# Transformer block: two causal attention families, memory cross-attention and gated feed-forward

A Trainium2 kernel in raw Bass, and a series of changes to it. Each change is traced through the code, then its result is given.

The kernel runs two families of eight causal attention heads, an attention over memory rows and a gated feed-forward, with every engine following its own hand-ordered stream. Weight slabs are loaded by the sync engine, the scalar engine copies each into `w_hi`, the vector engine forms `w_lo`, and the tensor engine's `product` combines the high and low halves. `plan_banks` gives every PSUM result a bank and a turn number; `claim` waits for the previous turn's `bank_free`, and the readers wait for `bank_full` and `bank_hi`. Within a head loop the four compute engines work on scores, probability transposes and values of neighbouring heads, with latent or memory projections fitted into three slots per head. Semaphore counts such as `w_hi_done`, `rstd_ready` and `sq_added` order the remaining traffic between engines.

## The inputs

The reference program's inputs, by name, type and shape:

~~~text
x: float32 [1, 512, 1024]
mem: float32 [1, 256, 1024]
mix_norm_g: float32 [1, 1024]
w_in: float32 [1, 1024, 2216]
cq_norm_g: float32 [1, 384]
ckv_norm_g: float32 [1, 256]
w_uq: float32 [1, 384, 768]
w_ukv: float32 [1, 256, 1024]
forget_bias: float32 [1, 8]
mla_out_g: float32 [1, 512]
fox_out_g: float32 [1, 512]
w_out: float32 [1, 1024, 1024]
mem_q_norm_g: float32 [1, 1024]
mem_kv_norm_g: float32 [1, 1024]
w_mq: float32 [1, 1024, 512]
w_mkv: float32 [1, 1024, 1024]
w_mo: float32 [1, 512, 1024]
ffn_norm_g: float32 [1, 1024]
w_gate: float32 [1, 1024, 2816]
w_up: float32 [1, 1024, 2816]
w_down: float32 [1, 2816, 1024]
final_norm_g: float32 [1024]
~~~

## The kernel

This version passes the check below. Parts that the changes do not touch are left out, as marked.

~~~python
from contextlib import ExitStack
import numpy as np
import concourse.bass as bass
from concourse import mybir
F32 = mybir.dt.float32
F32R = mybir.dt.float32r
BF16 = mybir.dt.bfloat16
ALU = mybir.AluOpType
ACT = mybir.ActivationFunctionType
AX = mybir.AxisListType
P = 128
D = 1024
SEQ = 512
MEM = 256
NT = SEQ // P
NM = MEM // P
KD = D // P
NH = 8
HD = 64
ROPE = 32
QK = HD + ROPE
Q_LORA = 384
KV_LORA = 256
CQ, CKV = Q_LORA // P, KV_LORA // P
H_MEM = 4
MEM_HD = 128
D_FF = 2816
NF = D_FF // P
HALF = 512
EPS = 1e-6
SLOT = 1024
TILE_ORDER = (3, 2, 0, 1)
RAW = 3
SPLIT = 2
MLA_SCALE = float(QK) ** -0.5
FOX_SCALE = float(HD) ** -0.5
MEM_SCALE = float(MEM_HD) ** -0.5
MASKED = 1e30
P_OFF = [0, 128, 384, 768]
P_COLS = 1280
NC_LAT = CQ + CKV
RF = ROPE + NH
MEMT_SLOT = (0, 5)
MEM_SQUARE_SLOT = 3
SLOTS = 3
def fitted(fam):
    plan = {}
    names, first = [("cT", c) for c in range(NC_LAT - 1)], 0
    if fam == 1:
        names, first = [("mk", h) for h in range(H_MEM)], 8 * SLOTS - 4 * H_MEM
        for m in range(NM):
            for half in range(2):
                plan[MEMT_SLOT[m] + half] = (("memT", m, half), 3)
    room, n = 8 * SLOTS - first, 4 * len(names)
    plan.update({first + q * room // n: (names[q // 4], q % 4) for q in range(n)})
    return plan
C_CQ, C_CKV, C_ROPE, C_QF, C_KF, C_VF, C_F = 0, 384, 640, 672, 1184, 1696, 2208
MEM_STEPS = ([("mq", 0), ("mq", 1), ("MS", 0), ("mq", 2), ("MPT", 0), ("MS", 1), ("mq", 3), ("MPV", 0), ("MPT", 1),
              ("MS", 2), ("MPV", 1), ("mo", 0, 0, 0), ("mo", 0, 0, 1), ("MPT", 2), ("MS", 3), ("MPV", 2),
              ("mo", 0, 0, 2), ("mo", 0, 0, 3), ("MPT", 3), ("MPV", 3)]
             + [("mo", 0, 2, t) for t in range(NT)] + [("mo", 1, k, t) for t in range(NT) for k in (0, 2)])
OUT_BANKS = [(4, 5, 7, 0), (1, 2, 3, 6)] * 2
class Banks:
    def __init__(self):
        self.turns = [0] * 8
        self.hi_turns = [0] * 8
        self.use = {}
    def add(self, key, bank, split=False):
        self.turns[bank] += 1
        if split:
            self.hi_turns[bank] += 1
        self.use[key] = (bank, self.turns[bank], self.hi_turns[bank])
def plan_banks():
    bk = Banks()
    for t in range(NT):
        for half in range(2):
            bk.add(("xT", t, half), 2 * t + half, True)
    for t in range(NT):
        bk.add(("vf", t), t, True)
    bk.add(("rf",), 4)
    for t in range(NT):
        bk.add(("qf", t), 4 + t)
    bk.add(("rft",), 0)
    bk.add(("cum",), 0)
    for t in range(NT):
        bk.add(("kf", t), t)
    s_turn = [0]
    def attention(heads):
        first, last = heads[0], heads[-1]
        plan = fitted(first // NH)
        def scores(g, i):
            bk.add(("S", g, i), s_turn[0] % 2)
            if i == 2:
                bk.use[("S", g, 0)] = bk.use[("S", g, 2)]
            s_turn[0] += 1
        def transposed(g, part):
            bk.add(("PT", g, part), (2, 3, 6)[part], True)
        def qkt(g):
            bk.add(("QT", g), 4, True)
            bk.add(("KT", g), 5, True)
        def fit(g, slot):
            name, quarter = plan.get((g - first) * SLOTS + slot, (None, 0))
            if name and (quarter == 0 or name[0] == "memT"):
                bk.add(name, 7, True)
        qkt(first)
        for g in heads:
            scores(g, 3)
            scores(g, 2)
            fit(g, 0)
            if g > first + 1:
                bk.add(("PV", g - 2), 6, True)
            if g < last:
                qkt(g + 1)
            if g > first:
                transposed(g - 1, 0)
            scores(g, 1)
            fit(g, 1)
            if g > first:
                transposed(g - 1, 1)
                transposed(g - 1, 2)
            fit(g, 2)
        bk.add(("PV", last - 1), 6, True)
        if first == 0:
            bk.add(("cT", NC_LAT - 1), 7, True)
        else:
            for t in range(NT):
                bk.add(("out", 0, t), OUT_BANKS[0][t])
        for part in range(3):
            transposed(last, part)
        bk.add(("PV", last), 6, True)
    attention(list(range(NH)))
    bk.add(("cssq",), 7)
# ... lines 133 to 173 left out
def build(nc, a, out):
    use = plan_banks()
    with ExitStack() as ctx:
        def sb(name, shape, dt=F32):
            return ctx.enter_context(nc.sbuf_tensor(name, shape, dt))
        def sem(name):
            return ctx.enter_context(nc.semaphore(name))
# ... lines 181 to 208 left out
        NNORM = 4 + 4 + 4 + 8 + 2 + 4 + 4 + 4
# ... lines 210 to 235 left out
        def region(start, *dims):
            n = int(np.prod(dims))
            ap = arena[:, start:start + n]
            if len(dims) == 2:
                ap = ap.rearrange("p (a b) -> p a b", a=dims[0])
            return ap
# ... lines 242 to 256 left out
        bank = [ctx.enter_context(nc.psum_tensor(f"bank{i}", [P, HALF], F32)) for i in range(8)]
# ... lines 258 to 298 left out
        def rows(w):
            return w.rearrange("(k p) n -> p k n", p=P)
        slabs = []
        def slab(key, *pieces):
            slabs.append((key, pieces))
# ... lines 304 to 337 left out
        NS = len(slabs)
# ... lines 339 to 368 left out
        def slab_cols(n):
            return slabs[n][1][0][0] * slabs[n][1][0][1]
        def split_of(key, k, c0, c1):
            n = number[key]
            width = slabs[n][1][0][1]
            s = slice(k * width + c0, k * width + c1)
            return w_hi[:, n % SPLIT, s], w_lo[:, n % SPLIT, s]
        N_X, N_CQ, N_CKV, N_OUT, N_MEM, N_H1, N_H2, N_H3 = 0, 4, 8, 12, 20, 22, 26, 30
        def ssq_step(col):
            return col + 1 if col < N_CQ else col - 15
        def norm_step(col):
            if col < N_CQ:
                return col + 1
            steps = {N_CQ: 5, N_CKV: 6, N_MEM: 7, N_OUT: 8, N_MEM + 1: 9, N_OUT + 4: 10}
            return steps[col] if col in steps else col - 11
        XN_X, XN_MEM, XN_H1, XN_H2, XN_H3 = 0, 4, 8, 12, 16
        def score_col(i):
            return 3 * P if i == 0 else 0
        def squares_added(g):
            return 3 * (g // NH) + (g % NH) // 2
        block = ctx.enter_context(nc.Block())
        @block.sync
        def _(sp):
            def load_slab(n):
# ... lines 393 to 396 left out
                for kk, width, c0, c1, src in pieces:
                    dst = w_raw[:, slot, 0:kk * width].rearrange("p (k n) -> p k n", k=kk)[:, :, c0:c1]
                    if isinstance(src, tuple):
                        dst = dst[:, 4 * src[0]:4 * src[0] + 4, :]
                        src = src[1]
                    sp.dma_start(dst, src).then_inc(w_loaded[slot], 16)
            for t in range(NT):
                sp.dma_start(resid[:, t, :], a["x"][0, t * P:(t + 1) * P, :]).then_inc(x_loaded[t], 16)
# ... lines 405 to 410 left out
            sp.dma_start(g_out[:, 0:4], a["fox_out_g"][0].rearrange("(c p) -> p c", p=P),
                         allow_slow_non_contiguous=True).then_inc(consts_loaded, 16)
            sp.dma_start(g_out[:, 4:8], a["mla_out_g"][0].rearrange("(c p) -> p c", p=P),
                         allow_slow_non_contiguous=True).then_inc(consts_loaded, 16)
            for g, name, n in ((g_lat[:, 0:CQ], "cq_norm_g", CQ), (g_lat[:, CQ:], "ckv_norm_g", CKV)):
                sp.dma_start(g, a[name][0].rearrange("(c p) -> p c", p=P),
                             allow_slow_non_contiguous=True).then_inc(consts_loaded, 16)
            def load_mem(m):
                sp.dma_start(mem_row, a["mem"][0, m * P:(m + 1) * P, :]).then_inc(mem_loaded[m], 16)
            for n in range(RAW, number[("ukv", 0)]):
                load_slab(n)
# ... lines 422 to 424 left out
            for h in range(2):
                sp.dma_start(g_memkv[h], a["mem_kv_norm_g"].partition_broadcast(P)[:, 0, h * HALF:(h + 1) * HALF]
                             ).then_inc(mem_loaded[0], 16)
            for n in range(number[("ukv", 0)], number[("mk", 1)]):
                load_slab(n)
# ... lines 430 to 450 left out
        def _(pool):
# ... lines 452 to 464 left out
            chain = [5]
            def link(ins):
                chain[0] += 1
                ins.then_inc(pool_chain, 1)
                pool.wait_ge(pool_chain, chain[0])
            def make_rstd(col, width, dim):
                if N_CQ <= col < N_MEM:
                    b, n, _ = use[("cssq",) if col < N_OUT else ("ssq", (col - N_OUT) // 4)]
                    pool.wait_ge(bank_free[b], n)
                else:
                    pool.wait_ge(ssq_ready, ssq_step(col))
                c = slice(col, col + width)
                link(pool.tensor_scalar(msq[:, c], ssq[:, c], 1.0 / dim, EPS, ALU.mult, ALU.add))
                pool.tensor_tensor(rstd[:, c], msq[:, c], neg_half[:, 0:width], ALU.pow).then_inc(rstd_ready, 1)
            for t in range(NT):
                make_rstd(N_X + t, 1, D)
# ... lines 481 to 487 left out
            def normalise(g, i):
                pool.wait_ge(inv_ready, 3 * g + {3: 1, 2: 2, 0: 2, 1: 3}[i])
                s = (g % 2) * P_COLS + P_OFF[i]
                p = resid_flat[:, s:s + P * (i + 1)]
                pool.tensor_scalar(p, p, row_inv[:, g, i:i + 1], None, ALU.mult).then_inc(probs_ready, 1)
            def add_squares(g):
                pair = (g % NH) // 2
                if g % 2 == 0 or pair == 0:
                    return
                pool.wait_ge(sq_ready, g + 1)
                n = squares_added(g)
                if n > 1:
                    pool.wait_ge(sq_added, n - 1)
                pool.tensor_tensor(sq_acc, sq_acc, sq_tmp[:, pair % 2, :], ALU.add).then_inc(sq_added, 1)
            def add_latent_squares(c):
                if c in (0, CQ):
                    return
                pool.wait_ge(lat_sq_ready, c + 1)
                if c > 1:
                    pool.wait_ge(lat_sq_added, 1)
                if c > CQ:
                    pool.wait_ge(lat_sq_added, 2)
                acc = lat_acc[:, 0 if c < CQ else 1, :]
                pool.tensor_tensor(acc, acc, lat_tmp, ALU.add).then_inc(lat_sq_added, 1)
            for fam in range(2):
                plan = fitted(fam)
                for g in range(fam * NH, (fam + 1) * NH):
                    for i in TILE_ORDER:
                        normalise(g, i)
                    if g > fam * NH + 1:
                        add_squares(g - 2)
                    if fam == 1 and g == NH + (MEM_SQUARE_SLOT - 1) // SLOTS:
                        make_rstd(N_MEM + 1, 1, D)
                    for slot in range(SLOTS):
                        name, quarter = plan.get((g % NH) * SLOTS + slot, (None, 0))
                        if fam == 0 and name and quarter == 3:
                            add_latent_squares(name[1])
                add_squares((fam + 1) * NH - 2)
                if fam == 0:
                    add_latent_squares(NC_LAT - 1)
                    make_rstd(N_CQ, 4, Q_LORA)
                    pool.wait_ge(rstd_ready, norm_step(N_CQ))
                    pool.tensor_scalar(q_scale[:, :], rstd[:, N_CQ:N_CQ + 4], -MLA_SCALE, None,
                                       ALU.mult).then_inc(q_scale_ready, 1)
                    make_rstd(N_CKV, 4, KV_LORA)
                add_squares((fam + 1) * NH - 1)
                if fam == 0:
                    make_rstd(N_MEM, 1, D)
                make_rstd(N_OUT + 4 * fam, 4, HALF)
            for base in (N_H1, N_H2, N_H3):
                for t in range(NT):
                    make_rstd(base + t, 1, D)
        @block.scalar
        def _(act):
            chain = [0]
            def full(key):
                b, n, _ = use[key]
                act.wait_ge(bank_full[b], n)
                return b
            def take_hi(key, dst, rows_=slice(0, P), cols=slice(0, HALF), scale=1.0, view=None):
                b = full(key)
                src = bank[b][rows_, cols]
                if view:
                    src = view(src)
                act.activation(dst, src, ACT.Copy, scale=scale).then_inc(bank_hi[b], 1)
            def summed(key):
                b, n, _ = use[key]
                act.wait_ge(bank_free[b], n)
            def split_slab(n):
# ... lines 557 to 562 left out
                act.activation(w_hi[:, n % SPLIT, 0:cols], w_raw[:, n % RAW, 0:cols], ACT.Copy).then_inc(w_hi_done, 1)
            def square_rows(src, junk, col):
                act.activation(junk, src, ACT.Square, accum_out=ssq[:, col:col + 1]).then_inc(ssq_ready, 1)
            def take_transposed_half(name, t, half, hi):
                take_hi((name, t, half), hi[:, 4 * half:4 * half + 4, t * P:(t + 1) * P],
                        view=lambda s: s.rearrange("p (c n) -> p c n", c=4))
            def take_transposed(name, t, hi):
                for half in range(2):
                    take_transposed_half(name, t, half, hi)
            def eat(key):
                if number[key] >= 1:
                    split_slab(number[key] + 1)
# ... lines 575 to 612 left out
            def exp_scores(g, i):
                b, n, _ = use[("S", g, i)]
                act.wait_ge(max_ready, 4 * g + {3: 1, 2: 3, 0: 3, 1: 4}[i])
                s = (g % 2) * P_COLS + P_OFF[i]
                w, c = P * (i + 1), score_col(i)
                ins = act.activation(resid_flat[:, s:s + w], bank[b][:, c:c + w], ACT.Exp, scale=-1.0,
                                     bias=neg_max[:, g, i:i + 1], accum_out=row_sum[:, g, i:i + 1])
                if i != 2:
                    ins.then_inc(bank_free[b], 1)
            def pt_hi_half(g, part):
                lo, hi = ((0, 512), (512, 1024), (1024, 1280))[part]
                take_hi(("PT", g, part), pt_hi[:, g % 2, lo:hi], cols=slice(0, hi - lo))
            def attention(first, last, o_hi):
                def qk_hi(g):
                    take_hi(("QT", g), qt_hi[0:QK, g % 2, :], rows_=slice(0, QK))
                    take_hi(("KT", g), kt_hi[0:QK, g % 2, :], rows_=slice(0, QK))
                def head_out(g):
                    r = slice(HD * (g % 2), HD * (g % 2) + HD)
                    pair = (g % NH) // 2
                    b, n, m = use[("PV", g)]
                    act.wait_ge(bank_full[b], n)
                    if pair == 3 and g % 2 == 0:
                        act.wait_ge(sq_added, squares_added(g - 4))
                    elif pair == 2 and g % 2 == 0 and g > NH:
                        act.wait_ge(sq_added, 3)
                    sq = sq_acc[r, :] if pair == 0 else sq_tmp[r, pair % 2, :]
                    act.activation(sq, bank[b][r, :], ACT.Square).then_inc(sq_ready, 1)
                    act.activation(o_hi[r, pair, :], bank[b][r, :], ACT.Copy,
                                   scale=g_out[r, g // 2:g // 2 + 1]).then_inc(bank_hi[b], 1)
                plan = fitted(first // NH)
                def fit(g, slot):
                    n = (g - first) * SLOTS + slot
                    name, quarter = plan.get(n, (None, 0))
                    if name and name[0] == "memT":
                        take_transposed_half(*name, mt_hi)
                    elif name:
                        fit_product(name, quarter)
                    if first and n == MEM_SQUARE_SLOT:
                        act.wait_ge(mem_loaded[1], 16)
                        square_rows(mem_row, mem_junk[1], N_MEM + 1)
                def fit_product(name, quarter):
                    if quarter == 0:
                        eat(name)
                    if quarter == 3:
                        b = full(name)
                        if name[0] == "mk":
                            take_hi(name, mk_hi[:, name[1], :], cols=slice(0, MEM))
                            return
                        c = name[1]
                        fam = 0 if c < CQ else 1
                        if c in (2, CQ + 1):
                            act.wait_ge(lat_sq_added, 1 if c == 2 else 2)
                        act.activation(lat_acc[:, fam, :] if c in (0, CQ) else lat_tmp, bank[b][:, :],
                                       ACT.Square).then_inc(lat_sq_ready, 1)
                        take_hi(name, ct_hi[:, c, :], scale=g_lat[:, c:c + 1])
                qk_hi(first)
                for g in range(first, last + 1):
                    for i in (3, 2, 0):
                        exp_scores(g, i)
                    fit(g, 0)
                    if g > first + 1:
                        head_out(g - 2)
                    if g < last:
                        qk_hi(g + 1)
                    if g > first:
                        pt_hi_half(g - 1, 0)
                    exp_scores(g, 1)
                    fit(g, 1)
                    if g > first:
                        pt_hi_half(g - 1, 1)
                        pt_hi_half(g - 1, 2)
                    fit(g, 2)
                if first == 0:
                    fit_product(("cT", NC_LAT - 1), 0)
                head_out(last - 1)
                if first == 0:
                    fit_product(("cT", NC_LAT - 1), 3)
                else:
                    for k in (4, 6):
                        eat(("out", 0, k))
                for part in range(3):
                    pt_hi_half(last, part)
                head_out(last)
            def take_ssq(fam):
                b = full(("ssq", fam))
                act.activation(ssq[:, N_OUT + 4 * fam:N_OUT + 4 * fam + 4], bank[b][:, 0:4],
                               ACT.Copy).then_inc(bank_free[b], 1)
            act.wait_ge(consts_loaded, 96)
            attention(0, NH - 1, of_hi)
            b = full(("cssq",))
            act.activation(ssq[:, N_CQ:N_CQ + 8], bank[b][:, 0:8], ACT.Copy).then_inc(bank_free[b], 1)
            for k in range(CQ):
                eat(("uq", k))
            act.wait_ge(q_scale_ready, 1)
            for t in range(NT):
                for n in range(2):
                    b = full(("uq", t, n))
                    act.activation(nat_q[:, t, 4 * n:4 * n + 4, :],
                                   bank[b][:, 0:384].rearrange("p (h c) -> p h c", h=4), ACT.Copy,
                                   scale=q_scale[:, t:t + 1]).then_inc(bank_free[b], 1)
            act.wait_ge(mem_loaded[0], 48)
            square_rows(mem_row, mem_junk[0], N_MEM)
            for k in range(CKV):
                eat(("ukv", k))
            act.wait_ge(rstd_ready, norm_step(N_CKV))
            for t in range(NT):
                for n in range(2):
                    b = full(("ukv", t, n))
                    kv = bank[b][:, :].rearrange("p (h s c) -> p h s c", h=4, s=2)
                    kv_scale = rstd[:, N_CKV + t:N_CKV + t + 1]
                    act.activation(nat_k[:, t, 4 * n:4 * n + 4, 0:HD], kv[:, :, 0, :], ACT.Copy,
                                   scale=kv_scale).then_inc(act_chain, 1)
                    act.activation(vm_hi[:, t, 256 * n:256 * n + 256].rearrange("p (h c) -> p h c", h=4),
                                   kv[:, :, 1, :], ACT.Copy, scale=kv_scale).then_inc(bank_hi[b], 1)
# ... lines 727 to 794 left out
        def _(dve):
            chain = [0]
            def link(ins):
                chain[0] += 1
                ins.then_inc(dve_chain, 1)
                dve.wait_ge(dve_chain, chain[0])
            def take_lo(key, dst, hi, rows_=slice(0, P), cols=slice(0, HALF), scale=None, view=None):
                b, n, m = use[key]
                dve.wait_ge(bank_hi[b], m)
# ... lines 804 to 818 left out
            def eat(key):
                if number[key] >= 1:
                    split_slab(number[key] + 1)
            def norm_rows(dst, src, col, gain):
                dve.wait_ge(rstd_ready, norm_step(col))
                return dve.scalar_tensor_tensor(dst, src, rstd[:, col:col + 1], gain, ALU.mult, ALU.mult)
            def take_transposed_half(name, t, half, hi, lo):
                s = (slice(None), slice(4 * half, 4 * half + 4), slice(t * P, (t + 1) * P))
                take_lo((name, t, half), lo[s], hi[s], view=lambda x: x.rearrange("p (c n) -> p c n", c=4))
            def take_transposed(name, t, hi, lo):
                for half in range(2):
                    take_transposed_half(name, t, half, hi, lo)
# ... lines 831 to 869 left out
            cum = bank[b][:, 0:NT * NH].rearrange("p (t h) -> p t h", t=NT)
            dve.tensor_scalar(nat_q[:, :, :, HD], cum, -1.0, None, ALU.mult).then_inc(krope_nat, 1)
            dve.tensor_copy(nat_k[:, :, :, HD + 1], cum).then_inc(bank_free[b], 1)
            for k in range(0, KD, 2):
                eat(("kf", k))
            def negated_max(g, i):
                b, n, _ = use[("S", g, i)]
                dve.wait_ge(bank_full[b], n)
                c = score_col(i)
                dve.tensor_reduce(neg_max[:, g, i:i + 1], bank[b][:, c:c + P * (i + 1)], AX.X,
                                  ALU.min).then_inc(max_ready, 1)
            def invert(g, i):
                b, n, _ = use[("S", g, i)]
                dve.wait_ge(bank_free[b], n)
                c = slice(0, 3, 2) if i == 2 else slice(i, i + 1)
                dve.reciprocal(row_inv[:, g, c], row_sum[:, g, c]).then_inc(inv_ready, 1)
            def pt_lo_half(g, part):
                lo, hi = ((0, 512), (512, 1024), (1024, 1280))[part]
                take_lo(("PT", g, part), pt_lo[:, g % 2, lo:hi], pt_hi[:, g % 2, lo:hi], cols=slice(0, hi - lo))
            def attention(first, last, o_hi, o_lo):
                def qk_lo(g):
                    r = slice(0, QK)
                    take_lo(("QT", g), qt_lo[r, g % 2, :], qt_hi[r, g % 2, :], rows_=r)
                    take_lo(("KT", g), kt_lo[r, g % 2, :], kt_hi[r, g % 2, :], rows_=r)
                def head_out(g):
                    r = slice(HD * (g % 2), HD * (g % 2) + HD)
                    c = (g % NH) // 2
                    take_lo(("PV", g), o_lo[r, c, :], o_hi[r, c, :], rows_=r, scale=g_out[r, g // 2:g // 2 + 1])
                plan = fitted(first // NH)
                def fit(g, slot):
                    n = (g - first) * SLOTS + slot
                    name, quarter = plan.get(n, (None, 0))
                    if name and name[0] == "memT":
                        take_transposed_half(*name, mt_hi, mt_lo)
                    elif name:
                        fit_product(name, quarter)
                    if first and n == MEM_SQUARE_SLOT + 1:
                        norm_memory(1)
                def fit_product(name, quarter):
                    if quarter == 0:
                        eat(name)
                    if quarter == 3:
                        c = name[1]
                        if name[0] == "mk":
                            take_lo(name, mk_lo[:, c, :], mk_hi[:, c, :], cols=slice(0, MEM))
                        else:
                            take_lo(name, ct_lo[:, c, :], ct_hi[:, c, :], scale=g_lat[:, c:c + 1])
                qk_lo(first)
                for g in range(first, last + 1):
                    negated_max(g, 3)
                    negated_max(g, 2)
                    negated_max(g, 0)
                    invert(g, 3)
                    invert(g, 2)
                    fit(g, 0)
                    if g > first + 1:
                        head_out(g - 2)
                    if g < last:
                        qk_lo(g + 1)
                    negated_max(g, 1)
                    if g > first:
                        pt_lo_half(g - 1, 0)
                    invert(g, 1)
                    fit(g, 1)
                    if g > first:
                        pt_lo_half(g - 1, 1)
                        pt_lo_half(g - 1, 2)
                    fit(g, 2)
                if first == 0:
                    fit_product(("cT", NC_LAT - 1), 0)
                head_out(last - 1)
                if first == 0:
                    fit_product(("cT", NC_LAT - 1), 3)
                else:
                    for k in (4, 6):
                        eat(("out", 0, k))
                for part in range(3):
                    pt_lo_half(last, part)
                head_out(last)
            def norm_memory(m):
                for h in range(2):
                    s = slice(h * HALF, (h + 1) * HALF)
                    norm_rows(mem_row[:, s], mem_row[:, s], N_MEM + m, g_memkv[h]).then_inc(xn_ready, 1)
            attention(0, NH - 1, of_hi, of_lo)
            b, n, _ = use[("KT", NH - 1)]
            dve.wait_ge(bank_full[b], n)
            dve.tensor_copy(nat_k[:, :, :, HD:QK],
                            kro[:, :, :].unsqueeze(2).to_broadcast([P, NT, NH, ROPE])).then_inc(krope_nat, 1)
            for k in range(CQ):
                eat(("uq", k))
            for n in range(2):
                b, turn, _ = use[("uq", NT - 1, n)]
                dve.wait_ge(bank_free[b], turn)
            q_rope = nat_q[:, :, :, HD:QK]
            for dst, which in ((q_cos, 0), (q_sin, 1)):
                table = rope_tab[:, which, :, :].unsqueeze(2).to_broadcast([P, NT, NH, ROPE])
                link(dve.tensor_tensor(dst, q_rope, table, ALU.mult))
            link(dve.tensor_tensor(q_rope[:, :, :, 0:16], q_cos[:, :, :, 0:16], q_sin[:, :, :, 16:32], ALU.subtract))
            dve.tensor_tensor(q_rope[:, :, :, 16:32], q_cos[:, :, :, 16:32], q_sin[:, :, :, 0:16],
                              ALU.add).then_inc(qrope_nat, 1)
            norm_memory(0)
            for k in range(CKV):
                eat(("ukv", k))
            for t in range(NT):
                for n in range(2):
                    s = slice(256 * n, 256 * n + 256)
                    take_lo(("ukv", t, n), vm_lo[:, t, s].rearrange("p (h c) -> p h c", h=4),
                            vm_hi[:, t, s].rearrange("p (h c) -> p h c", h=4),
                            scale=rstd[:, N_CKV + t:N_CKV + t + 1],
                            view=lambda x: x.rearrange("p (h s c) -> p h s c", h=4, s=2)[:, :, 1, :])
            attention(NH, 2 * NH - 1, om_hi, om_lo)
            dve.wait_ge(x_again, 16)
            for stage in range(4):
                if stage:
                    for k in (4, 6) if stage < 2 else (0, 2):
                        eat(("out", stage, k))
                fam, s = stage // 2, slice(HALF * (stage % 2), HALF * (stage % 2) + HALF)
                dve.wait_ge(rstd_ready, norm_step(N_OUT + 4 * fam))
                for t in range(NT):
                    b, n, _ = use[("out", stage, t)]
# ... lines 990 to 993 left out
                    dve.scalar_tensor_tensor(resid[:, t, s], bank[b][:, :],
                                             rstd[:, N_OUT + 4 * fam + t:N_OUT + 4 * fam + t + 1], resid[:, t, s],
                                             ALU.mult, ALU.add).then_inc(bank_free[b], 1)
            dve.wait_ge(late_loaded, 48)
            for t in range(NT):
# ... lines 999 to 1007 left out
            for step in MEM_STEPS:
# ... lines 1009 to 1012 left out
                elif kind == "MS":
# ... lines 1014 to 1019 left out
                    for u in range(2):
# ... lines 1021 to 1023 left out
                        for t in range(2 * u, 2 * u + 2):
                            p = work_flat[:, (h % 2) * D + t * MEM:(h % 2) * D + (t + 1) * MEM]
                            dve.tensor_scalar(p, p, row_inv[:, h, t:t + 1], None, ALU.mult).then_inc(inv_ready, 1)
                elif kind == "MPT":
                    for j in range(NM):
# ... lines 1029 to 1046 left out
            def dve_ffn(f):
# ... lines 1048 to 1051 left out
                if f >= 2:
                    dve.wait_ge(h_lo_done, f - 1)
                    dve.wait_ge(h_hi_done, f - 1)
                dve.tensor_tensor(h_buf[:, f % 2, :], bank[b][:, :], silu_buf[:, f % 2, :], ALU.mult).then_inc(h_done, 1)
                dve.wait_ge(h_hi_done, f + 1)
                dve.tensor_tensor(ht_lo[:, f, :], h_buf[:, f % 2, :], ht_hi[:, f, :].bitcast(F32),
# ... lines 1058 to 1082 left out
        def _(pe):
            def claim(key):
                b, n, _ = use[key]
                if n > 1:
                    pe.wait_ge(bank_free[b], n - 1)
                return b
            def ready(key):
                b, n, _ = use[key]
                pe.wait_ge(bank_free[b], n)
            def product(dst, a_hi, a_lo, b_hi, b_lo, first, last):
                pe.matmul(dst, a_hi, b_hi, start=first, stop=False, skip_group_check=True)
                pe.matmul(dst, a_hi, b_lo, start=False, stop=False, skip_group_check=True)
                return pe.matmul(dst, a_lo, b_hi, start=False, stop=last, skip_group_check=True)
            def slab_ready(key):
                pe.wait_ge(w_lo_done, number[key] + 1)
            def transpose_half(name, t, half, src):
                b = claim((name, t, half))
                for c in range(4):
                    mm = pe.transpose(bank[b][:, c * P:(c + 1) * P],
                                      src[:, (4 * half + c) * P:(4 * half + c + 1) * P], ident[:, :])
                mm.then_inc(bank_full[b], 1)
            def transpose_rows(name, t, src):
                for half in range(2):
                    transpose_half(name, t, half, src)
            def tokens_times_weights(keys, out_key, lhs_hi, lhs_lo, cols, chunks, halves=1, tile_ready=None,
                                     after_first=None):
                per = slabs[number[keys[0]]][1][0][0]
                for s, key in enumerate(keys):
# ... lines 1111 to 1128 left out
                    if s == 0 and after_first:
                        after_first()
            def in_projection(name, tile_ready=None, after_first=None):
                tokens_times_weights([(name, k) for k in range(0, KD, 2)], lambda t, n: (name, t), xt_hi, xt_lo,
                                     HALF, list(range(KD)), tile_ready=tile_ready, after_first=after_first)
            def transposed_ready(name, t):
                ready((name, t, 0))
                ready((name, t, 1))
# ... lines 1137 to 1169 left out
            def attention(first, last, v_hi, v_lo):
                def qk_transposes(g):
                    h = g % NH
                    for name, src in (("QT", nat_q), ("KT", nat_k)):
                        b = claim((name, g))
                        for t in range(NT):
                            mm = pe.transpose(bank[b][0:QK, t * P:(t + 1) * P], src[:, t, h, :], ident[:, :])
                        mm.then_inc(bank_full[b], 1)
                def scores(g, *tiles):
                    b = claim(("S", g, tiles[0]))
                    if tiles[0] == 3:
                        ready(("QT", g))
                        ready(("KT", g))
                    for i in tiles:
                        w = P * (i + 1)
                        q, k = slice(i * P, w), slice(0, w)
                        c = score_col(i)
                        product(bank[b][:, c:c + w], qt_hi[0:QK, g % 2, q], qt_lo[0:QK, g % 2, q],
                                kt_hi[0:QK, g % 2, k], kt_lo[0:QK, g % 2, k], True, False)
                        mm = pe.matmul(bank[b][:, c + i * P:c + w], ident_bf[:, :], mask_bf[:, :], start=False,
                                       stop=True, skip_group_check=True)
                    mm.then_inc(bank_full[b], 1)
                def probs_transposes(g, part):
                    if part == 0:
                        pe.wait_ge(probs_ready, 4 * (g + 1))
                    b = claim(("PT", g, part))
                    blocks = (((0, 0), (1, 0), (2, 0), (3, 0)), ((1, 1), (2, 1), (3, 1), (3, 3)),
                              ((2, 2), (3, 2)))[part]
                    for n, (i, j) in enumerate(blocks):
                        s = (g % 2) * P_COLS + P_OFF[i] + j * P
                        mm = pe.transpose(bank[b][:, n * P:(n + 1) * P], resid_flat[:, s:s + P], ident[:, :])
                    mm.then_inc(bank_full[b], 1)
                def values(g):
                    b = claim(("PV", g))
                    c = (g % NH) // 2
                    for part in range(3):
                        ready(("PT", g, part))
                    for j, s in enumerate((0, 512, 1024, 896)):
                        w = SEQ - P * j
                        vs = slice(c * P, (c + 1) * P)
                        mm = product(bank[b][:, P * j:SEQ], v_hi[:, j, vs], v_lo[:, j, vs],
                                     pt_hi[:, g % 2, s:s + w], pt_lo[:, g % 2, s:s + w], j == 0, j == NT - 1)
                    mm.then_inc(bank_full[b], 1)
                plan = fitted(first // NH)
                def fit(g, slot):
                    name, quarter = plan.get((g - first) * SLOTS + slot, (None, 0))
                    if not name:
                        return
                    if name[0] == "memT":
                        if name[2] == 0:
                            pe.wait_ge(xn_ready, XN_MEM + 2 * (name[1] + 1))
                        transpose_half(*name, mem_row)
                        return
                    fit_product(name, quarter)
                def fit_product(name, quarter):
                    if quarter == 0:
                        slab_ready(name)
                        claim(name)
                        if name == ("mk", 0):
                            transposed_ready("memT", 0)
                            transposed_ready("memT", 1)
                    rhs = (xt_hi, xt_lo) if name[0] == "cT" else (mt_hi, mt_lo)
                    width = SEQ if name[0] == "cT" else MEM
                    mm = weights_times_tokens(name, (2 * quarter, 2 * quarter + 1), slice(0, width), *rhs,
                                              where=slice(0, width))
                    if quarter == 3:
                        mm.then_inc(bank_full[use[name][0]], 1)
                qk_transposes(first)
                for g in range(first, last + 1):
                    scores(g, 3)
                    scores(g, 2, 0)
                    fit(g, 0)
                    if g > first + 1:
                        values(g - 2)
                    if g < last:
                        qk_transposes(g + 1)
                    if g > first:
                        probs_transposes(g - 1, 0)
                    scores(g, 1)
                    fit(g, 1)
                    if g > first:
                        probs_transposes(g - 1, 1)
                        probs_transposes(g - 1, 2)
                    fit(g, 2)
                if first == 0:
                    for quarter in range(2):
                        fit_product(("cT", NC_LAT - 1), quarter)
                values(last - 1)
                if first == 0:
                    for quarter in range(2, 4):
                        fit_product(("cT", NC_LAT - 1), quarter)
                else:
                    out_projection(0)
# ... lines 1263 to 1265 left out
            def out_projection(stage):
                fam = stage // 2
                tokens_times_weights([("out", stage, k) for k in ((4, 6) if stage < 2 else (0, 2))],
                                     lambda t, n: ("out", stage, t), *((of_hi, of_lo), (om_hi, om_lo))[fam],
                                     HALF, [0, 1, 2, 3])
            def sum_over_features(b, col, squares):
                for t in range(NT):
                    mm = pe.matmul(bank[b][:, col + t:col + t + 1], squares[:, t * P:(t + 1) * P], ones[:, 0:1],
                                   start=True, stop=True)
                return mm
            def sum_squares(fam):
                b = claim(("ssq", fam))
                pe.wait_ge(sq_added, 3 * (fam + 1))
                sum_over_features(b, 0, sq_acc).then_inc(bank_full[b], 1)
            for t in range(NT):
# ... lines 1281 to 1286 left out
            def latents_ready(t):
# ... lines 1288 to 1290 left out
                if t == NT - 1:
                    b = claim(("cssq",))
                    pe.wait_ge(lat_sq_ready, NC_LAT)
                    pe.wait_ge(lat_sq_added, NC_LAT - 2)
                    sum_over_features(b, 0, lat_acc[:, 0, :])
                    sum_over_features(b, 4, lat_acc[:, 1, :]).then_inc(bank_full[b], 1)
# ... lines 1297 to 1328 left out
            for t in range(NT):
                pe.wait_ge(xn_ready, XN_H1 + t + 1)
                transpose_rows("h1T", t, h_rows[t])
            def with_all_tokens(key, name=None):
                if name is None:
                    weights_times_tokens(key, range(KD), slice(0, SEQ), xt_hi, xt_lo
# ... lines 1335 to 1395 left out
            def claim_gate(f):
                if f >= 4:
                    pe.wait_ge(silu_done, f - 3)
                    pe.wait_ge(h_done, f - 3)
# ... lines 1400 to 1446 left out
_INS = ["x", "mem", "mix_norm_g", "w_in", "cq_norm_g", "ckv_norm_g", "w_uq", "w_ukv", "forget_bias", "mla_out_g",
        "fox_out_g", "w_out", "mem_q_norm_g", "mem_kv_norm_g", "w_mq", "w_mkv", "w_mo", "ffn_norm_g", "w_gate",
        "w_up", "w_down", "final_norm_g"]
def rope_tables():
    inv = (1.0 / (np.float32(10000.0) ** (np.arange(0, ROPE, 2, dtype=np.float32) / np.float32(ROPE)))).astype(np.float32)
    ang = np.arange(SEQ, dtype=np.float32)[:, None] * inv[None, :]
    cos, sin = np.cos(ang).astype(np.float32), np.sin(ang).astype(np.float32)
    both = [np.concatenate([m, m], axis=1) for m in (cos, sin)]
    return np.stack(both)
def kernel(**inputs):
# ... lines 1457 to 1462 left out
    for name in _INS + ["rope"]:
        v = _np.ascontiguousarray(inputs[name]) if name != "rope" else rope_tables()
        arrays[f"in_{name}_dram"] = v
        aps[name] = nc.dram_tensor(f"in_{name}_dram", v.shape, _mybir.dt.from_np(v.dtype), kind="ExternalInput").ap()
    out = nc.dram_tensor("out_0_dram", (1, SEQ, D), _mybir.dt.float32, kind="ExternalOutput").ap()
# ... lines 1468 to 1471 left out
~~~

## The check

Each version is built for the chip and then run in the instruction-level simulator with its race detector on. The run must end, and the outputs must be finite and agree with the reference within bounds. A version can fail by a data race (a PSUM bank conflict among them), a semaphore race, a deadlock, NaN or inf, wrong values, a read of memory that it has not written, or a refusal by the build. The simulator fills memory that was never written with NaN and refuses most reads of bytes that still belong to an earlier tile.

## Change 1, to the kernel above

~~~diff
--- before.py
+++ after.py
@@ -84,7 +84,7 @@
     bk.add(("cum",), 0)
     for t in range(NT):
         bk.add(("kf", t), t)
-    s_turn = [0]
+    s_turn, pt_turn = [0], [0]
     def attention(heads):
         first, last = heads[0], heads[-1]
         plan = fitted(first // NH)
@@ -94,7 +94,8 @@
                 bk.use[("S", g, 0)] = bk.use[("S", g, 2)]
             s_turn[0] += 1
         def transposed(g, part):
-            bk.add(("PT", g, part), (2, 3, 6)[part], True)
+            bk.add(("PT", g, part), 2 + pt_turn[0] % 2, True)
+            pt_turn[0] += 1
         def qkt(g):
             bk.add(("QT", g), 4, True)
             bk.add(("KT", g), 5, True)
@@ -107,10 +108,10 @@
             scores(g, 3)
             scores(g, 2)
             fit(g, 0)
+            if g < last:
+                qkt(g + 1)
             if g > first + 1:
                 bk.add(("PV", g - 2), 6, True)
-            if g < last:
-                qkt(g + 1)
             if g > first:
                 transposed(g - 1, 0)
             scores(g, 1)
@@ -651,8 +652,6 @@
                         act.wait_ge(mem_loaded[1], 16)
                         square_rows(mem_row, mem_junk[1], N_MEM + 1)
                 def fit_product(name, quarter):
-                    if quarter == 0:
-                        eat(name)
                     if quarter == 3:
                         b = full(name)
                         if name[0] == "mk":
@@ -670,10 +669,10 @@
                     for i in (3, 2, 0):
                         exp_scores(g, i)
                     fit(g, 0)
+                    if g < last:
+                        qk_hi(g + 1)
                     if g > first + 1:
                         head_out(g - 2)
-                    if g < last:
-                        qk_hi(g + 1)
                     if g > first:
                         pt_hi_half(g - 1, 0)
                     exp_scores(g, 1)
@@ -682,8 +681,12 @@
                         pt_hi_half(g - 1, 1)
                         pt_hi_half(g - 1, 2)
                     fit(g, 2)
+                    for slot in range(SLOTS):
+                        name, quarter = plan.get((g - first) * SLOTS + slot, (None, 0))
+                        if name and quarter == 0 and name[0] != "memT":
+                            eat(name)
                 if first == 0:
-                    fit_product(("cT", NC_LAT - 1), 0)
+                    eat(("cT", NC_LAT - 1))
                 head_out(last - 1)
                 if first == 0:
                     fit_product(("cT", NC_LAT - 1), 3)
@@ -906,8 +909,6 @@
                     if first and n == MEM_SQUARE_SLOT + 1:
                         norm_memory(1)
                 def fit_product(name, quarter):
-                    if quarter == 0:
-                        eat(name)
                     if quarter == 3:
                         c = name[1]
                         if name[0] == "mk":
@@ -922,10 +923,10 @@
                     invert(g, 3)
                     invert(g, 2)
                     fit(g, 0)
+                    if g < last:
+                        qk_lo(g + 1)
                     if g > first + 1:
                         head_out(g - 2)
-                    if g < last:
-                        qk_lo(g + 1)
                     negated_max(g, 1)
                     if g > first:
                         pt_lo_half(g - 1, 0)
@@ -935,8 +936,12 @@
                         pt_lo_half(g - 1, 1)
                         pt_lo_half(g - 1, 2)
                     fit(g, 2)
+                    for slot in range(SLOTS):
+                        name, quarter = plan.get((g - first) * SLOTS + slot, (None, 0))
+                        if name and quarter == 0 and name[0] != "memT":
+                            eat(name)
                 if first == 0:
-                    fit_product(("cT", NC_LAT - 1), 0)
+                    eat(("cT", NC_LAT - 1))
                 head_out(last - 1)
                 if first == 0:
                     fit_product(("cT", NC_LAT - 1), 3)
@@ -1239,10 +1244,10 @@
                     scores(g, 3)
                     scores(g, 2, 0)
                     fit(g, 0)
+                    if g < last:
+                        qk_transposes(g + 1)
                     if g > first + 1:
                         values(g - 2)
-                    if g < last:
-                        qk_transposes(g + 1)
                     if g > first:
                         probs_transposes(g - 1, 0)
                     scores(g, 1)
~~~

The change alternates the `PT` parts between banks 2 and 3, places the next head's `QT`/`KT` work before `PV` of head `g - 2`, and moves the slab `eat` calls to the end of each head. Two things are to be checked: whether `plan_banks` numbers every bank's turns in the order the engines take them, and whether each slab is split before `slab_ready` waits for it.

`transposed` takes `2 + pt_turn[0] % 2` and steps the counter once per part, so even heads get banks 2, 3, 2 and odd heads 3, 2, 3; 24 parts per family keep the parity. Part 2 claims the bank of part 0 and waits for `pt_lo_half(g - 1, 0)`. That follows `negated_max(g, 1)`, whose `scores(g, 1)` the tensor engine issues before part 2, so the wait clears. `QT`, `KT` and `PV` keep banks 4, 5 and 6, and the swap is made in the plan and on all three engines. `OUT_BANKS[0]`, (4, 5, 7, 0), holds none of 2, 3, 6, which the last head needs.

`eat(key)` splits the slab after `key`. For `cT`, quarter 0 falls at slots 0, 6, 12, 18, so the calls end heads 0, 2, 4, 6, and each precedes the next name's start by a full head. For `mk` the slots are 8, 12, 16, 20: the calls end local heads 2, 4, 5, 6, while `mk` 1, 2, 3 start in heads 4, 5, 6. Each name is eaten once on both engines, so every `slab_ready` count arrives.

Verdict: it passes the check.

Result: the version passed the check.

## Change 2, on top of change 1

~~~diff
--- before.py
+++ after.py
@@ -40,7 +40,7 @@
 P_COLS = 1280
 NC_LAT = CQ + CKV
 RF = ROPE + NH
-MEMT_SLOT = (0, 5)
+MEMT_SLOT = (0, 6)
 MEM_SQUARE_SLOT = 3
 SLOTS = 3
 def fitted(fam):
@@ -59,7 +59,7 @@
               ("MS", 2), ("MPV", 1), ("mo", 0, 0, 0), ("mo", 0, 0, 1), ("MPT", 2), ("MS", 3), ("MPV", 2),
               ("mo", 0, 0, 2), ("mo", 0, 0, 3), ("MPT", 3), ("MPV", 3)]
              + [("mo", 0, 2, t) for t in range(NT)] + [("mo", 1, k, t) for t in range(NT) for k in (0, 2)])
-OUT_BANKS = [(4, 5, 7, 0), (1, 2, 3, 6)] * 2
+OUT_BANKS = [(4, 7, 0, 1), (2, 3, 5, 6)] * 2
 class Banks:
     def __init__(self):
         self.turns = [0] * 8
@@ -84,7 +84,7 @@
     bk.add(("cum",), 0)
     for t in range(NT):
         bk.add(("kf", t), t)
-    s_turn, pt_turn = [0], [0]
+    s_turn = [0]
     def attention(heads):
         first, last = heads[0], heads[-1]
         plan = fitted(first // NH)
@@ -94,8 +94,7 @@
                 bk.use[("S", g, 0)] = bk.use[("S", g, 2)]
             s_turn[0] += 1
         def transposed(g, part):
-            bk.add(("PT", g, part), 2 + pt_turn[0] % 2, True)
-            pt_turn[0] += 1
+            bk.add(("PT", g, part), (2, 3, 5)[part], True)
         def qkt(g):
             bk.add(("QT", g), 4, True)
             bk.add(("KT", g), 5, True)
@@ -524,17 +523,16 @@
                         if fam == 0 and name and quarter == 3:
                             add_latent_squares(name[1])
                 add_squares((fam + 1) * NH - 2)
+                add_squares((fam + 1) * NH - 1)
                 if fam == 0:
                     add_latent_squares(NC_LAT - 1)
                     make_rstd(N_CQ, 4, Q_LORA)
                     pool.wait_ge(rstd_ready, norm_step(N_CQ))
-                    pool.tensor_scalar(q_scale[:, :], rstd[:, N_CQ:N_CQ + 4], -MLA_SCALE, None,
-                                       ALU.mult).then_inc(q_scale_ready, 1)
+                    link(pool.tensor_scalar(q_scale[:, :], rstd[:, N_CQ:N_CQ + 4], -MLA_SCALE, None, ALU.mult))
                     make_rstd(N_CKV, 4, KV_LORA)
-                add_squares((fam + 1) * NH - 1)
+                make_rstd(N_OUT + 4 * fam, 4, HALF)
                 if fam == 0:
                     make_rstd(N_MEM, 1, D)
-                make_rstd(N_OUT + 4 * fam, 4, HALF)
             for base in (N_H1, N_H2, N_H3):
                 for t in range(NT):
                     make_rstd(base + t, 1, D)
@@ -652,6 +650,8 @@
                         act.wait_ge(mem_loaded[1], 16)
                         square_rows(mem_row, mem_junk[1], N_MEM + 1)
                 def fit_product(name, quarter):
+                    if quarter == 0:
+                        eat(name)
                     if quarter == 3:
                         b = full(name)
                         if name[0] == "mk":
~~~

The change reassigns the `PT` and `OUT_BANKS` banks, shifts `MEMT_SLOT`, reorders the pool engine's tail with `q_scale` passed through `link`, and adds an `eat(name)` to the scalar engine's `fit_product`. Two things are to be checked: whether the scalar engine splits each slab once so that `w_hi_done` counts slabs, and whether `q_scale_ready` and `rstd_ready` reach their awaited counts in the order assumed.

`fitted(0)` puts quarter 0 of `("cT", 0)` at slot 0. In head 0 the scalar engine runs `eat(name)` inside `fit_product` at `fit(0, 0)`, and again in the `range(SLOTS)` loop closing the head. Both reach `split_slab(number[key] + 1)` for one slab: the same half of `w_hi` is written twice and `w_hi_done` rises by two. The vector engine's `fit_product` has no `eat`; it splits that slab once, at the head's end, on the count the first copy supplies. The latest scalar work it has waited for is `exp_scores(0, 1)`, through `invert(0, 1)`, and the second copy is the next activation. Its write of `w_hi` is unordered with the vector engine's read: a data race. The surplus also reaches the next slab's count before its copy; after head 7 the vector engine's split in `eat(("cT", NC_LAT - 1))` no longer waits for the scalar copy, so a chip could read a stale half.

The pool tail is wrong too. `link` raises `pool_chain` in place of the increment that `act.wait_ge(q_scale_ready, 1)` awaits, and `N_OUT` becomes the seventh `rstd_ready`, which `norm_step` gives to `N_MEM`. Both lie behind eight heads, so head 0 breaks first.

Verdict: it fails with a data race.

Result: the version failed with a data race.

~~~text
RaceCondition: Single-core race (core 0)
READ(w_hi) without proper synchronization with prior op WRITE(w_hi) which is Activation instruction #52, but this READ is only synchronized with Activation instructions through #51.
Prior Instruction I-703 : ACT Activation wait:S[bank_full3]>=3 out=[dt.float32r@w_hi_set:[[2048, 128], [1, 1024]]] in=[dt.float32@w_raw_set+2048:[[3072, 128], [1, 1024]], 0, 1, 0] func=ActivationFunctionType.Copy  update:S[w_hi_done]++1
Current Instruction I-1769 : DVE TensorTensor wait:S[w_hi_done]>=15 out=[dt.float32r@w_lo_set:[[2048, 128], [1, 1024]]] in=[dt.float32@w_raw_set+2048:[[3072, 128], [1, 1024]], dt.float32@w_hi_set:[[2048, 128], [1, 1024]]] op=AluOpType.subtract  update:S[w_lo_done]++1
~~~

## Change 3, on top of change 1

~~~diff
--- before.py
+++ after.py
@@ -40,7 +40,7 @@
 P_COLS = 1280
 NC_LAT = CQ + CKV
 RF = ROPE + NH
-MEMT_SLOT = (0, 5)
+MEMT_SLOT = (0, 6)
 MEM_SQUARE_SLOT = 3
 SLOTS = 3
 def fitted(fam):
@@ -59,7 +59,7 @@
               ("MS", 2), ("MPV", 1), ("mo", 0, 0, 0), ("mo", 0, 0, 1), ("MPT", 2), ("MS", 3), ("MPV", 2),
               ("mo", 0, 0, 2), ("mo", 0, 0, 3), ("MPT", 3), ("MPV", 3)]
              + [("mo", 0, 2, t) for t in range(NT)] + [("mo", 1, k, t) for t in range(NT) for k in (0, 2)])
-OUT_BANKS = [(4, 5, 7, 0), (1, 2, 3, 6)] * 2
+OUT_BANKS = [(4, 7, 0, 1), (2, 3, 5, 6)] * 2
 class Banks:
     def __init__(self):
         self.turns = [0] * 8
@@ -84,7 +84,7 @@
     bk.add(("cum",), 0)
     for t in range(NT):
         bk.add(("kf", t), t)
-    s_turn, pt_turn = [0], [0]
+    s_turn = [0]
     def attention(heads):
         first, last = heads[0], heads[-1]
         plan = fitted(first // NH)
@@ -94,8 +94,7 @@
                 bk.use[("S", g, 0)] = bk.use[("S", g, 2)]
             s_turn[0] += 1
         def transposed(g, part):
-            bk.add(("PT", g, part), 2 + pt_turn[0] % 2, True)
-            pt_turn[0] += 1
+            bk.add(("PT", g, part), (2, 3, 5)[part], True)
         def qkt(g):
             bk.add(("QT", g), 4, True)
             bk.add(("KT", g), 5, True)
~~~

The change puts the third `PT` part in bank 5, regroups `OUT_BANKS`, and moves the second `memT` transposes one slot later. Two things are to be checked: whether `KT` and the third `PT` part take bank 5 in the planned order without a circular wait, and whether the banks held by `out` stage 0 are apart from those the last head's `PT` and `PV` need.

In each head between the first and the last the plan adds `("KT", g + 1)` to bank 5 and later `("PT", g - 1, 2)`, so the turns run KT 0, KT 1, KT 2, PT 0, KT 3, PT 1 and onward. The tensor engine issues `qk_transposes(g + 1)` before `probs_transposes(g - 1, 2)`, the scalar engine `qk_hi(g + 1)` before `pt_hi_half(g - 1, 2)`, the vector engine `qk_lo(g + 1)` before `pt_lo_half(g - 1, 2)`: one order everywhere. The claim for the `PT` part waits for `qk_lo(g + 1)`, whose inputs the tensor engine has already issued in head g. The claim for `KT` waits for `pt_lo_half(g - 2, 2)`, work of head g - 1. No wait reaches forward, so no circle forms.

`OUT_BANKS[0]` is (4, 7, 0, 1). The vector engine frees these in its `stage` loop, after `attention` returns, while the last head still needs `PT` banks 2, 3, 5 and `PV` bank 6. The sets are disjoint. The moved `memT` slots 6 and 7 follow `norm_memory(1)` at slot 4 and precede `mk` at slot 8, so bank 7 keeps its order.

Verdict: it passes the check.

Result: the version passed the check.

## Change 4, on top of change 3

~~~diff
--- before.py
+++ after.py
@@ -59,7 +59,7 @@
               ("MS", 2), ("MPV", 1), ("mo", 0, 0, 0), ("mo", 0, 0, 1), ("MPT", 2), ("MS", 3), ("MPV", 2),
               ("mo", 0, 0, 2), ("mo", 0, 0, 3), ("MPT", 3), ("MPV", 3)]
              + [("mo", 0, 2, t) for t in range(NT)] + [("mo", 1, k, t) for t in range(NT) for k in (0, 2)])
-OUT_BANKS = [(4, 7, 0, 1), (2, 3, 5, 6)] * 2
+OUT_BANKS = [(4, 5, 7, 0), (1, 2, 3, 6)] * 2
 class Banks:
     def __init__(self):
         self.turns = [0] * 8
@@ -94,7 +94,7 @@
                 bk.use[("S", g, 0)] = bk.use[("S", g, 2)]
             s_turn[0] += 1
         def transposed(g, part):
-            bk.add(("PT", g, part), (2, 3, 5)[part], True)
+            bk.add(("PT", g, part), (2, 3, 6)[part], True)
         def qkt(g):
             bk.add(("QT", g), 4, True)
             bk.add(("KT", g), 5, True)
~~~

The change returns the third `PT` part to bank 6 and `OUT_BANKS` to its earlier grouping, keeping the later `MEMT_SLOT` and the `QT`/`KT`-before-`PV` order. Two things are to be checked: whether `PV` and the third `PT` part take their turns of bank 6 in the planned order on every engine, and whether `out` stage 0 holds no bank the last head needs.

In head g the plan adds `("PV", g - 2)` to bank 6 and later `("PT", g - 1, 2)`, so a family's sixteen turns alternate: PT 0, PV 0, PT 1, PV 1, up to PT 7, PV 7. In the head loop the tensor engine issues `values(g - 2)` before `probs_transposes(g - 1, 2)`; the scalar and vector engines run `head_out(g - 2)` before `pt_hi_half(g - 1, 2)` and `pt_lo_half(g - 1, 2)`. The claim for `PV` waits for the same `bank_free` count as `ready(("PT", g, part))` at part 2 in `values`, supplied one head earlier in the loop. The claim for the `PT` part waits for the vector engine's `head_out(g - 2)`, which needs scores, `QT`, `KT` and `PV` results issued before it and, on the scalar engine, `sq_added` counts of earlier heads. `QT` and `KT` sit in banks 4 and 5, so placing them first disturbs no turn of bank 6.

`OUT_BANKS[0]` is (4, 5, 7, 0), freed only in the `stage` loop after `attention`. The last head's `QT`, `KT` and scores are finished by then, and what remains takes `PT` banks 2, 3, 6 and `PV` bank 6. No held bank is needed, so the last head completes.

Verdict: it passes the check.

Result: the version passed the check.

## Change 5, on top of change 3

~~~diff
--- before.py
+++ after.py
@@ -59,7 +59,7 @@
               ("MS", 2), ("MPV", 1), ("mo", 0, 0, 0), ("mo", 0, 0, 1), ("MPT", 2), ("MS", 3), ("MPV", 2),
               ("mo", 0, 0, 2), ("mo", 0, 0, 3), ("MPT", 3), ("MPV", 3)]
              + [("mo", 0, 2, t) for t in range(NT)] + [("mo", 1, k, t) for t in range(NT) for k in (0, 2)])
-OUT_BANKS = [(4, 7, 0, 1), (2, 3, 5, 6)] * 2
+OUT_BANKS = [(4, 5, 7, 0), (1, 2, 3, 6)] * 2
 class Banks:
     def __init__(self):
         self.turns = [0] * 8
@@ -94,7 +94,7 @@
                 bk.use[("S", g, 0)] = bk.use[("S", g, 2)]
             s_turn[0] += 1
         def transposed(g, part):
-            bk.add(("PT", g, part), (2, 3, 5)[part], True)
+            bk.add(("PT", g, part), (2, 3, 6)[part], True)
         def qkt(g):
             bk.add(("QT", g), 4, True)
             bk.add(("KT", g), 5, True)
@@ -527,13 +527,11 @@
                     add_latent_squares(NC_LAT - 1)
                     make_rstd(N_CQ, 4, Q_LORA)
                     pool.wait_ge(rstd_ready, norm_step(N_CQ))
-                    pool.tensor_scalar(q_scale[:, :], rstd[:, N_CQ:N_CQ + 4], -MLA_SCALE, None,
-                                       ALU.mult).then_inc(q_scale_ready, 1)
+                    link(pool.tensor_scalar(q_scale[:, :], rstd[:, N_CQ:N_CQ + 4], -MLA_SCALE, None, ALU.mult))
                     make_rstd(N_CKV, 4, KV_LORA)
-                add_squares((fam + 1) * NH - 1)
+                make_rstd(N_OUT + 4 * fam, 4, HALF)
                 if fam == 0:
                     make_rstd(N_MEM, 1, D)
-                make_rstd(N_OUT + 4 * fam, 4, HALF)
             for base in (N_H1, N_H2, N_H3):
                 for t in range(NT):
                     make_rstd(base + t, 1, D)
@@ -651,6 +649,8 @@
                         act.wait_ge(mem_loaded[1], 16)
                         square_rows(mem_row, mem_junk[1], N_MEM + 1)
                 def fit_product(name, quarter):
+                    if quarter == 0:
+                        eat(name)
                     if quarter == 3:
                         b = full(name)
                         if name[0] == "mk":
@@ -668,10 +668,10 @@
                     for i in (3, 2, 0):
                         exp_scores(g, i)
                     fit(g, 0)
+                    if g > first + 1:
+                        head_out(g - 2)
                     if g < last:
                         qk_hi(g + 1)
-                    if g > first + 1:
-                        head_out(g - 2)
                     if g > first:
                         pt_hi_half(g - 1, 0)
                     exp_scores(g, 1)
~~~

The change restores earlier `PT` and `OUT_BANKS` banks, edits the pool engine's tail around `q_scale`, `add_squares` and `make_rstd`, and on the scalar engine adds `eat(name)` to `fit_product` and puts `head_out` before `qk_hi`. Two things are to be checked: whether the pool engine raises `q_scale_ready`, `sq_added` and `rstd_ready` as their waiters assume, and whether `w_hi_done` counts each slab once.

In family 0 the pool loop adds squares for heads 3 and 5; `add_squares(6)` returns at once and the call for head 7 is removed, so `sq_added` stops at 2 while `sum_squares(0)` waits for 3. `link` raises `pool_chain` in place of the increment that `act.wait_ge(q_scale_ready, 1)` awaits, and `N_OUT` takes the seventh `rstd_ready`, which `norm_step` gives to `N_MEM`. These are faults, but this tail runs only after eight heads are normalised.

`fitted(0)` starts `("cT", 0)` at slot 0. In head 0 the scalar engine calls `eat(name)` in `fit_product`, then again in the `range(SLOTS)` loop: one slab, two writes of the same half of `w_hi`, and two steps of `w_hi_done`. The vector engine splits that slab once, at the head's end, on the count of the first copy. Its latest wait on scalar work, in `invert(0, 1)`, covers `exp_scores(0, 1)`, and the second copy is the activation after that. The write and the vector engine's read of `w_hi` are unordered: a data race in head 0. Later counts run early as well, so on a chip a later split could read stale halves.

Verdict: it fails with a data race.

Result: the version failed with a data race.

~~~text
RaceCondition: Single-core race (core 0)
READ(w_hi) without proper synchronization with prior op WRITE(w_hi) which is Activation instruction #52, but this READ is only synchronized with Activation instructions through #51.
Prior Instruction I-697 : ACT Activation wait:S[bank_full3]>=3 out=[dt.float32r@w_hi_set:[[2048, 128], [1, 1024]]] in=[dt.float32@w_raw_set+2048:[[3072, 128], [1, 1024]], 0, 1, 0] func=ActivationFunctionType.Copy  update:S[w_hi_done]++1
Current Instruction I-1763 : DVE TensorTensor wait:S[w_hi_done]>=15 out=[dt.float32r@w_lo_set:[[2048, 128], [1, 1024]]] in=[dt.float32@w_raw_set+2048:[[3072, 128], [1, 1024]], dt.float32@w_hi_set:[[2048, 128], [1, 1024]]] op=AluOpType.subtract  update:S[w_lo_done]++1
~~~
